# A change to a kernel

A Trainium2 kernel in raw Bass. Each change is traced through the code before it is run; then its result is given, and at the end why.

## The inputs

From the reference program:

~~~python
D_MODEL = 1024
BATCH = 1
SEQ = 256
DEPTH = 2
DEC_BATCH = 8
DEC_SEQ = 8
PAST_LEN = 2048
PAGE_SIZE = 128
N_RET_HEADS = 4
RET_DK = D_MODEL // N_RET_HEADS
RET_DV = 2 * RET_DK
RET_QK = N_RET_HEADS * RET_DK
RET_V = N_RET_HEADS * RET_DV
RET_CHUNK = 128
ROPE_BASE = 10000.0
D_CONV = D_MODEL
CONV_WIDTH = 31
D_FF = ((8 * D_MODEL // 3 + 255) // 256) * 256
N_IN = 2 * RET_QK + 2 * RET_V + 2 * D_CONV + 2 * D_MODEL
EPS = 1e-6
kernel_name = "retnet_conformer_gated_hybrid_step"
_drawn_inputs = setup_inputs
def setup_inputs(seed: int = 0) -> dict:
    key = jax.random.key(seed)
    ks = jax.random.split(key, 24)
    f32 = jnp.float32
    def nrm(k, shape, scale):
        return jax.random.normal(k, shape, f32) * scale
    def gain(k, shape):
        return 1.0 + 0.02 * jax.random.normal(k, shape, f32)
    return {
        "x_prompt": nrm(ks[0], (BATCH, SEQ, D_MODEL), 1.0),
        "x_sample": nrm(ks[1], (DEC_BATCH, DEC_SEQ, D_MODEL), 1.0),
        "state_ret": nrm(ks[2], (DEPTH, DEC_BATCH, N_RET_HEADS, RET_DK, RET_DV), 0.5),
        "state_conv": nrm(ks[3], (DEPTH, DEC_BATCH, CONV_WIDTH - 1, D_CONV), 0.5),
        "g_mix_pre": gain(ks[4], (DEPTH, D_MODEL)),
        "g_mix_post": gain(ks[5], (DEPTH, D_MODEL)),
        "g_ffn_pre": gain(ks[6], (DEPTH, D_MODEL)),
        "g_ffn_post": gain(ks[7], (DEPTH, D_MODEL)),
        "w_in": nrm(ks[8], (DEPTH, D_MODEL, N_IN), D_MODEL ** -0.5),
        "b_gate": nrm(ks[9], (DEPTH, 2 * D_MODEL), 0.02),
        "ret_gn_gain": gain(ks[10], (DEPTH, RET_V)),
        "w_ret_out": nrm(ks[11], (DEPTH, RET_V, D_MODEL), RET_V ** -0.5),
        "conv_w": nrm(ks[12], (DEPTH, CONV_WIDTH, D_CONV), CONV_WIDTH ** -0.5),
        "conv_b": nrm(ks[13], (DEPTH, D_CONV), 0.02),
        "conv_ln_g": gain(ks[14], (DEPTH, D_CONV)),
        "conv_ln_b": nrm(ks[15], (DEPTH, D_CONV), 0.02),
        "w_conv_out": nrm(ks[16], (DEPTH, D_CONV, D_MODEL), D_CONV ** -0.5),
        "w_o": nrm(ks[17], (DEPTH, D_MODEL, D_MODEL), D_MODEL ** -0.5),
        "w_ffn_gate": nrm(ks[18], (DEPTH, D_MODEL, D_FF), D_MODEL ** -0.5),
        "w_ffn_up": nrm(ks[19], (DEPTH, D_MODEL, D_FF), D_MODEL ** -0.5),
        "w_ffn_down": nrm(ks[20], (DEPTH, D_FF, D_MODEL), D_FF ** -0.5),
    }
def setup_inputs(seed=0):
    import zlib
    import numpy as np
    out = dict(_drawn_inputs(seed))
    spreads = {}
    factors = {'g_ffn_post': 3.184,
     'b_gate': 5.913,
     'ret_gn_gain': 3.303,
     'conv_ln_g': 2.692,
     'conv_ln_b': 3.048}
    for name, (base, spread) in spreads.items():
        noise = np.random.default_rng([zlib.crc32(name.encode()), seed]).standard_normal(out[name].shape)
        drawn = base * np.exp(spread * noise) if base else spread * noise
        out[name] = __import__('jax').numpy.asarray(drawn.astype(out[name].dtype))
    for name, factor in factors.items():
        out[name] = (out[name] * factor).astype(out[name].dtype)
    return out
~~~

## The kernel

This version passes the check below. Parts that the changes do not touch are left out, as marked.

~~~python
import itertools
import math
from contextlib import ExitStack
import numpy as np
import concourse.bass as bass
from concourse import mybir
F32 = mybir.dt.float32
F32R = mybir.dt.float32r
ALU = mybir.AluOpType
ACT = mybir.ActivationFunctionType
ds = bass.ds
P = 128
D = 1024
DEPTH = 2
SEQ = 256
DB, DS = 8, 8
PAST = 2048
T = SEQ + DB * DS
HEADS = 4
DK, DV = 256, 512
TAPS = 31
# ... lines 22 to 24 left out
KT = D // P
FT = FF // P
VT = HEADS * DV // P
UB = 8
RING = 4
SBUF_END = 229344
AHEAD = 3
U_CIN, U_HEAD, U_GB, U_RET, U_CO, U_WO, U_GU, U_DOWN, UNITS = 0, 16, 64, 72, 96, 104, 112, 156, 180
# ... lines 33 to 36 left out
RSTDS, RS_CONV, RS_POST, RS_FFN, RS_POST2 = 5, 1, 2, 3, 4
# ... lines 38 to 41 left out
FREE_PAIRS, H_TILES = 4, ((0, 1, 2), (3, 4, 5), (6, 7))
# ... lines 43 to 61 left out
    before = []
# ... lines 63 to 67 left out
QUADS, QUAD = 4, 4
# ... lines 69 to 73 left out
C_COS, C_SIN, C_MASK, C_KDEC, C_KS, C_KM, C_VS, C_VM, C_QDEC, C_CD, C_ID = 0, 320, 640, 2432, 2440, 2444, 2448, 2449, 2452, 2708, 2712
# ... lines 75 to 77 left out
G_MIXPRE, G_MIXPOST, G_FFNPRE, G_FFNPOST, G_GATE, G_RET, G_LNG, G_LNB, G_CB, G_CW = 0, 8, 16, 24, 32, 48, 64, 72, 80, 88
NPAR = G_CW + KT * TAPS
def program(nc, w, xin, consts, params, r_in, c_in, x_out, rp_out, rs_out, cp_out, cs_out):
    ctx = ExitStack()
    with ctx:
        def sem(name):
            return ctx.enter_context(nc.semaphore(name))
        at = [-(-nc.sbuf_base // 32) * 32]
        def sb(name, *shape, dtype=F32, offset=None):
            where = at[0] if offset is None else offset
            if offset is None:
                at[0] += -(-4 * math.prod(shape) // 32) * 32
            return nc.alloc_sbuf_tensor_at(name, [P, *shape], dtype, offset=where)
        wring = [sb(f"wring{i}", UB, P) for i in range(RING)]
        whi = [sb(f"whi{i}", UB, P, dtype=F32R) for i in range(RING)]
        wlo = [sb(f"wlo{i}", UB, P, dtype=F32R) for i in range(RING)]
# ... lines 94 to 99 left out
        sig = sb("sig", 4, T)
        tmp_at = at[0]
        tmp = sb("tmp", 4, T)
        con = sb("con", NCONST)
# ... lines 104 to 110 stand in the diff
        rs3, nm3 = sb("rs3", 3), sb("nm3", 3)
        sts = sb("sts", 2, P, dtype=F32R)
        sm = sb("sm", 2 * 4 * DS)
        shs = sb("shs", 2 * 4 * DS, dtype=F32R)
        qkv_at = at[0]
        qkv = sb("qkv", 8, T)
        sgb = sb("sgb", KT, T, offset=qkv_at)
        sq8 = sb("sq8", KT, T, offset=qkv_at)
        go_at = at[0]
        go = sb("go", VT, T)
        zhi = sb("zhi", KT, T, dtype=F32R, offset=go_at)
        zlo = sb("zlo", KT, T, dtype=F32R, offset=go_at + KT * T * 4)
        sqz = sb("sqz", KT, T, offset=go_at + KT * T * 4)
        uhi = sb("uhi", KT, T, dtype=F32R, offset=go_at)
        ulo = sb("ulo", KT, T, dtype=F32R, offset=go_at + KT * T * 4)
# ... lines 126 to 132 stand in the diff
        khs = sb("khs", 2, DK, dtype=F32R)
        vst = sb("vst", 2, DV, dtype=F32R)
        vhs = sb("vhs", 2, DV, dtype=F32R, offset=tmp_at)
        vtok = sb("vtok", 2, DV)
# ... lines 137 to 142 left out
        cw = sb("cw", KT * (1 + TAPS), offset=vdup_at)
# ... lines 144 to 146 left out
        past = sb("past", KT, DB, DS, offset=sg_at)
        ptap = sb("ptap", KT, DB, DS, offset=sg_at + KT * DB * DS * 4)
# ... lines 149 to 159 left out
        bank = [ctx.enter_context(nc.psum_tensor(f"bank{i}", [P, 512], F32)) for i in range(8)]
        aux = bank[4:7]
        X = bank[7]
# ... lines 163 to 166 left out
        lo_done = sem("lo_done")
        unit_done = sem("unit_done")
        aux_done = sem("aux_done")
        stat_done = sem("stat_done")
        sig_done = sem("sig_done")
        v_copied = sem("v_copied")
        sq_done = sem("sq_done")
        sq_paired = sem("sq_paired")
        x_halves = sem("x_halves")
        sq_halves = sem("sq_halves")
        ffn_up = sem("ffn_up")
        stat_read = sem("stat_read")
        rstd_done = sem("rstd_done")
        act_aux = sem("act_aux")
        zsig_done = sem("zsig_done")
        dve_aux = sem("dve_aux")
        memset_done = sem("memset_done")
        pad_zeroed = sem("pad_zeroed")
        gpre_loaded = sem("gpre_loaded")
        ux_hi, ux_ready, cin_step = sem("ux_hi"), sem("ux_ready"), sem("cin_step")
        h_value, h_hi, h_ready = sem("h_value"), sem("h_hi"), sem("h_ready")
        dup_ready, k_signed, v_signed = sem("dup_ready"), sem("k_signed"), sem("v_signed")
        bn_done, mv_done, ln_done, rs_done, nm_done, o_normed = (sem(n) for n in ("bn_done", "mv_done", "ln_done", "rs_done", "nm_done", "o_normed"))
        conv_sum = sem("conv_sum")
        g_hi, g_ready = sem("g_hi"), sem("g_ready")
        z_hi, z_ready = sem("z_hi"), sem("z_ready")
# ... lines 193 to 202 left out
        conv_norm = sem("conv_norm")
        ret_gated = sem("ret_gated")
        merge_step = sem("merge_step")
        y_copied = sem("y_copied")
        post_step = sem("post_step")
        ffn_step = sem("ffn_step")
        x_loaded, par_loaded, con_loaded = sem("x_loaded"), sem("par_loaded"), sem("con_loaded")
        u_loaded = sem("u_loaded")
        u_saved = sem("u_saved")
        cw_loaded = sem("cw_loaded")
        r_loaded = [sem(f"r_loaded{i}") for i in range(2)]
        r_stored = [sem(f"r_stored{i}") for i in range(2)]
        pst_stored = sem("pst_stored")
# ... lines 216 to 219 left out
            return sg if hd % 2 else sig
        def g_(c):
            return par[:, c:c + 1]
# ... lines 223 to 231 stand in the diff
                    sp.dma_start(wring[s][:, :, :], w[i * RING + s]).then_inc(w_ready[s], 16)
            for s in range(RING):
                sp.wait_ge(w_ready[s], (DEPTH * UNITS // RING + 1) * 16)
            for i, (k, n) in enumerate(MIX_GROUPS):
                sp.wait_ge(post_step, (DEPTH - 1) * POSTS + (POSTS0 + 2 * i + 2))
                sp.dma_start(x_out[:, k:k + n, :], x[:, k:k + n, :]).then_inc(x_stored, 16)
            sp.wait_ge(x_stored, len(MIX_GROUPS) * 16)
        @block.gpsimd
        def _(pool):
# ... lines 241 to 244 left out
            def past_taps(l, past, ptap, bias, weights, paced=False):
                weights = weights.rearrange("p (n k) -> p n k", n=KT)
                for k in range(PAD):
                    n = min(DS, PAD - k)
                    tap = weights[:, :, k:k + 1].rearrange("p n (b t) -> p n b t", b=1).to_broadcast([P, KT, DB, n])
                    if paced:
                        pool.wait_ge(unit_done, (l - 1) * UNITS + (U_GU + FFN_FIRST + k * TAP_UNITS // PAD))
                    if k:
                        pool.wait_ge(sample_conv_step, l * SAMPLE_OPS + 2 * k - 1)
                    pool.tensor_tensor(window(ptap if k else past, 0, n), window(us, k, n), tap, ALU.mult).then_inc(sample_conv_step, 1)
                    if k:
                        pool.wait_ge(sample_conv_step, l * SAMPLE_OPS + 2 * k)
                        pool.tensor_tensor(window(past, 0, n), window(past, 0, n), window(ptap, 0, n), ALU.add).then_inc(sample_conv_step, 1)
                bias = bias.rearrange("p (n b t) -> p n b t", b=1, t=1).to_broadcast([P, KT, DB, DS])
                pool.wait_ge(sample_conv_step, l * SAMPLE_OPS + PAST_OPS - 1)
                pool.tensor_tensor(window(us, 0, DS), past[:, :, :, :], bias, ALU.add).then_inc(sample_conv_step, 1)
            def new_taps(l, hd):
                weights = par[:, G_CW:G_CW + KT * TAPS].rearrange("p (n k) -> p n k", n=KT)
                out = acc[:, :, SEQ:T].rearrange("p n (b t) -> p n b t", b=DB)
                pool.wait_ge(unit_done, l * UNITS + U_HEAD + (hd + 1) * HEAD_UNITS + NEW_TAP_UNIT)
                for i in NEW_TAPS[hd]:
# ... lines 266 to 269 left out
                    pool.tensor_tensor(window(stap, 0, n), window(us, PAD, n), tap, ALU.mult).then_inc(sample_conv_step, 1)
# ... lines 271 to 298 left out
            def conv_pair_sum(l, pair):
# ... lines 300 to 304 left out
                else:
                    pool.wait_ge(sample_conv_step, (l + 1) * SAMPLE_OPS)
                a = acc[:, 0:2, :] if pair == 1 else pairs[:, :, :]
# ... lines 308 to 318 stand in the diff
                if l == 0:
# ... lines 320 to 326 stand in the diff
                pool.dma_start(cs_out[l], us[:, :, :, :]).then_inc(u_saved, 16)
                pool.wait_ge(u_saved, l * 32 + 32)
                for hd in range(HEADS - 1):
# ... lines 330 to 337 left out
                pool.wait_ge(sq_done, l * SQS + (SQ_CONV + KT))
# ... lines 339 to 341 left out
                if l + 1 < DEPTH:
                    pool.wait_ge(m_ready, l * 8 + 8)
                    load_past(l + 1)
                    pool.dma_start(cw[:, :], params[l + 1, :, G_CB:NPAR]).then_inc(cw_loaded, 16)
                    pool.wait_ge(u_loaded, l * 16 + 32)
                    pool.wait_ge(cw_loaded, l * 16 + 16)
                    past_taps(l + 1, past, ptap, cw[:, 0:KT], cw[:, KT:KT * (1 + TAPS)], paced=True)
# ... lines 349 to 355 stand in the diff
        def _(pe):
            def unit(l, q, j, g, rhs, k0=0, n=UB, start=True, stop=True, ready=None, between=None):
                pe.wait_ge(lo_done, l * UNITS + q * RING + (j + 1))
                for k in range(n):
                    if ready is not None:
                        ready(k0 + k)
                    hi, lo = rhs(k0 + k)
                    pe.matmul(bank[g][:, 0:T], whi[j][:, k, :], hi, start=start and k == 0, stop=False)
                    pe.matmul(bank[g][:, 0:T], whi[j][:, k, :], lo, start=False, stop=False)
                    mm = pe.matmul(bank[g][:, 0:T], wlo[j][:, k, :], hi, start=False, stop=stop and k == n - 1)
                    if k == n - 1:
                        mm.then_inc(unit_done, 1)
                    if between is not None:
                        between(k)
            def tile_of(hi, lo):
                return lambda k: (hi[:, k, :], lo[:, k, :])
            h_tile, u_tile = tile_of(hhi, hlo), tile_of(uhi, ulo)
            def first_units(l, q, rhs, hi_ready, ready, between=None):
                pe.wait_ge(lo_done, l * UNITS + (q * RING + AHEAD))
                for k in range(UB):
                    hi, lo = rhs(k)
                    hi_ready(k)
                    for j in range(AHEAD):
                        pe.matmul(bank[j][:, 0:T], whi[j][:, k, :], hi, start=(k == 0), stop=False)
                        pe.matmul(bank[j][:, 0:T], wlo[j][:, k, :], hi, start=False, stop=False)
                    ready(k)
                    for j in range(AHEAD):
                        mm = pe.matmul(bank[j][:, 0:T], whi[j][:, k, :], lo, start=False, stop=(k == UB - 1))
                        if k == UB - 1:
# ... lines 385 to 390 stand in the diff
            def square_mean(l, sq0, k):
                pe.wait_ge(sq_done, l * SQS + (sq0 + k + 1))
                return pe.matmul(X[:, 0:T], ones_d[:, :], sq8[:, k, :], start=False, stop=(k == KT - 1))
            def paired_square_mean(l, sub, i):
                pe.wait_ge(sq_paired, l * 6 + (3 * sub + i + 1))
                pe.matmul(X[:, 0:T], ones_d[:, :], sq8[:, 2 * i + 1, :], start=(i == 0), stop=False)
# ... lines 397 to 401 left out
            def stat(l, i, src, n, ones, sq=None, out=X):
                for k in range(n):
                    if sq is not None:
                        sq(k)
                    mm = pe.matmul(out[:, 0:T], ones[:, :], src(k), start=(k == 0), stop=(k == n - 1))
# ... lines 407 to 422 left out
            def early(l, hd, j, first=False):
                H = l * HEADS + hd
                ident = con[:, C_ID:C_ID + P]
                def value_rows(c):
                    for e in range(4):
                        mm = pe.transpose(aux[(A_V + c) % 3][:, e * P:(e + 1) * P], qkv[:, 4 + e, c * P:(c + 1) * P], ident)
                    mm.then_inc(aux_done, 1)
                if j == 8:
# ... lines 431 to 433 left out
                    for c in range(2):
                        for d in range(2):
                            mm = pe.transpose(aux[0][:, c * DK + d * P:c * DK + (d + 1) * P], qkv[:, 2 + d, c * P:(c + 1) * P], ident)
                    mm.then_inc(aux_done, 1)
                    pe.wait_ge(dup_ready, H * 6 + 2)
                    for g in range(2):
                        for d in range(2):
                            mm = pe.transpose(aux[1][:, g * DK + d * P:g * DK + (d + 1) * P], kdup[:, d, g, :], ident)
                    mm.then_inc(aux_done, 1)
                if j == 9:
# ... lines 444 to 449 left out
                    for g in range(2):
                        for d in range(2):
                            mm = pe.matmul(b[:, SEQ + P + 32 * g:SEQ + P + 32 * (g + 1)], kdup[:, d, g, :],
# ... lines 453 to 459 left out
                if j == 11:
                    pe.wait_ge(dup_ready, H * 6 + 6)
                    for g in range(2):
                        aux_free(H, A_VS + g)
                        for e in range(4):
                            mm = pe.transpose(aux[(A_VS + g) % 3][:, e * P:(e + 1) * P], vdup[:, e, g, :], ident)
                        mm.then_inc(aux_done, 1)
            def late_out(l, hd, p):
# ... lines 468 to 473 left out
                mm = pe.matmul(o[:, :], stm[:, p * P:(p + 1) * P], vtok[:, 0, :], start=True, stop=(p == 0))
                if p == 1:
                    mm = pe.matmul(o[:, :], stm[:, SEQ:SEQ + P], vtok[:, 1, :], start=False, stop=True)
# ... lines 477 to 483 left out
            def late_query(l, hd, q):
                pe.wait_ge(r_loaded[q % 2], (l * HEADS + hd) * 32 + (q // 2 + 1) * 16)
                for i in range(QUAD):
                    mm = pe.matmul(X[32 * i:32 * i + 2 * DS, :], qz[:, q % 2, q // 2 * QUAD + i, :], state[q % 2][:, i, :],
# ... lines 488 to 513 left out
            def late_prompt_state(l, hd, d):
# ... lines 515 to 517 left out
                for c in range(2):
                    mm = pe.matmul(ring(pos)[:, :], kdec[:, c, d * P:(d + 1) * P], vtok[:, c, :],
                                   start=(c == 0), stop=(c == 1))
                mm.then_inc(aux_done, 1)
# ... lines 522 to 537 left out
            def head(l, hd, first):
                H = l * HEADS + hd
                for j in range(HEAD_UNITS):
# ... lines 541 to 553 left out
                    unit(l, hd * 3 + (U_HEAD // RING + j // RING), j % RING, j % 4, h_tile,
                         between=None if first else lambda k: late(l, hd - 1, j, k))
                    early(l, hd, j, first)
            def h_read(l, k):
# ... lines 558 to 573 stand in the diff
                    return mm
                def x_both(k):
                    if k == 5:
                        x_half(0)
                    if k == 6:
                        x_half(1).then_inc(stat_done, 1)
# ... lines 580 to 603 stand in the diff
                    head(l, hd, False)
                for n in range(KT):
                    if n < 4:
                        pe.wait_ge(sg_ready, l * 16 + (13 + n))
# ... lines 608 to 612 left out
                    unit(l, u // RING, u % RING, n % 4, h_tile, between=lambda k: late(l, HEADS - 1, n, k))
                for n in range(KT):
# ... lines 615 to 621 left out
                    if n == 2:
                        pe.wait_ge(conv_sum, l * 7 + 4)
                        pe.matmul(X[:, 0:T], ones_d[:, :], pairs[:, 0, :], start=True, stop=True).then_inc(stat_done, 1)
# ... lines 625 to 632 left out
                    if n == 4:
                        pe.wait_ge(stat_read, l * STATS + (ST_CMEAN + 1))
                        pe.wait_ge(conv_sum, l * 7 + 7)
                        pe.matmul(X[:, 0:T], ones_d[:, :], sqz[:, 0, :], start=True, stop=True).then_inc(stat_done, 1)
# ... lines 637 to 648 left out
                for n in range(KT):
# ... lines 650 to 654 left out
                    unit(l, u // RING, u % RING, n % 4, h_tile,
                         ready=(lambda k: pe.wait_ge(m_ready, l * 8 + (k + 1))) if n == 0 else None,
                         between=lambda k: square_means(l, 0, SQ_POST, n, k))
                square_mean(l, SQ_POST, KT - 1).then_inc(stat_done, 1)
                keep_clock(12)
                def half_mean(i):
# ... lines 661 to 663 left out
                    for k in (4 * i, 4 * i + 1):
                        mm = pe.matmul(X[:, 0:T], ones_d[:, :], sq8[:, k, :], start=(k == 0), stop=(k == 5))
# ... lines 666 to 678 left out
                for n in range(KT):
# ... lines 680 to 683 left out
                    for p in range(3):
                        u = U_DOWN + 3 * n + p
                        unit(l, u // RING, u % RING, n % 4, tile_of(fhi, flo), k0=8 * p, n=min(8, FT - 8 * p),
                             start=(p == 0), stop=(p == 2),
                             ready=(lambda k: pe.wait_ge(f_ready, l * FT + (k + 1))) if n == 0 else None,
                             between=(lambda k: square_means(l, 1, SQ_POST2, n, k)) if p == 0 else None)
# ... lines 690 to 693 left out
        def _(act):
            def split(l, u):
                v = u + AHEAD
                s = v % RING
                act.wait_ge(w_ready[s], l * (UNITS // RING * 16) + (v // RING + 1) * 16)
                if v >= RING:
                    act.wait_ge(unit_done, l * UNITS + (v + 1 - RING))
                act.activation(whi[s][:, :, :], wring[s][:, :, :], ACT.Copy).then_inc(hi_done, 1)
            def gemm(l, u):
                act.wait_ge(unit_done, l * UNITS + (u + 1))
            def log_exp_table():
                act.preload_act_table_set("natural_log_exp_and_others")
# ... lines 706 to 756 left out
            def head(l, hd, first):
                H = l * HEADS + hd
                for j in range(HEAD_UNITS):
# ... lines 760 to 762 left out
                    if 4 <= j < 8:
# ... lines 764 to 766 left out
                        act.activation(qkv[:, j, :], bank[j % 4][:, 0:T], ACT.Copy).then_inc(v_copied, 1)
                    if j == 8:
                        act.wait_ge(rope_step, H * ROPES + ROPES)
                        act.wait_ge(v_copied, H * 4 + 4)
                        for t0, n, buf in ((2, 2, kdup), (4, 4, vdup)):
                            for i in range(n):
                                src = qkv[:, t0 + i, SEQ:T].rearrange("p (b o t) -> p b o t", b=DB, o=1).to_broadcast([P, DB, 4, DS])
                                act.activation(buf[:, i, :, :].rearrange("p g (b o t) -> p (g b) o t", b=4, o=4), src,
                                               ACT.Copy).then_inc(dup_ready, 1)
                    if j == 9:
                        act.wait_ge(aux_done, H * AUX_HEAD + (A_KTS + 1))
                        act.activation(khs[:, :, :], aux[1][:, :].rearrange("p (g d) -> p g d", g=2), ACT.Copy,
                                       scale=con[:, ds(hd + C_KS, 1)]).then_inc(k_signed, 1)
                    if j == 10:
                        act.wait_ge(sample_masked, H + 1)
                        act.activation(shs[:, :], sm[:, :], ACT.Copy, scale=col(C_SS, 1)).then_inc(score_signed, 1)
                    if j >= 8:
                        if first:
                            act.wait_ge(u_ready, l * 16 + (2 * (j - 4) + 2))
                        act.wait_ge(unit_done, l * UNITS + hd * HEAD_UNITS + (U_HEAD + j + 1))
                        act.activation(gates(hd)[:, j - 8, :], bank[j % 4][:, 0:T], ACT.Silu).then_inc(sg_ready, 1)
                    if j == 10:
                        for c in range(2):
                            act.wait_ge(aux_done, H * AUX_HEAD + (A_V + c + 1))
                            act.activation(vtok[:, c, :], aux[(A_V + c) % 3][:, :], ACT.Copy).then_inc(act_aux, 1)
                    if j == 11:
                        for g in range(2):
                            act.wait_ge(aux_done, H * AUX_HEAD + (A_VS + g + 1))
                            act.activation(vhs[:, g, :], aux[(A_VS + g) % 3][:, :], ACT.Copy, scale=col(C_VS, 1)).then_inc(v_signed, 1)
# ... lines 796 to 798 left out
            def squares_of_products(l, u0, ustep, sq0):
                for n in range(KT):
                    for p in range(ustep):
                        split(l, u0 + ustep * n + p)
                    act.wait_ge(unit_done, l * UNITS + (u0 + ustep * n + ustep))
                    act.activation(sq8[:, n, :], bank[n % 4][:, 0:T], ACT.Square).then_inc(sq_done, 1)
            def halves_of_h(l, tiles):
# ... lines 806 to 816 stand in the diff
            def half_of_z(l, k):
                act.wait_ge(conv_norm, l * 24 + (16 + k + 1))
                act.activation(zhi[:, k, :], acc[:, k, :], ACT.Copy).then_inc(z_hi, 1)
# ... lines 820 to 843 stand in the diff
                            act.wait_ge(u_ready, l * 16 + (2 * (n - 4) + 2))
                        gemm(l, U_CIN + 2 * n)
                        sigmoid(sig[:, n % 4, :], bank[(2 * n) % 4][:, 0:T])
                    split(l, U_CIN + 2 * n + 1)
# ... lines 848 to 852 left out
                for n in range(KT):
                    split(l, U_GB + n)
                    late(l, HEADS - 1, n, True)
                    gemm(l, U_GB + n)
                    sigmoid(sgb[:, n, :], bank[n % 4][:, 0:T], bias=g_(G_GATE + 8 + n))
                    if n >= 5:
                        c = n - 5
                        act.wait_ge(dve_aux, l * (HEADS * AUX_DVE) + AUX_DVE * (c + 1))
                        act.activation(ghi[:, 4 * c:4 * c + 4, :], go[:, 4 * c:4 * c + 4, :], ACT.Copy).then_inc(g_hi, 1)
                act.wait_ge(pst_stored, l * (HEADS * 16) + HEADS * 16)
                for j in range(4):
                    act.wait_ge(dve_aux, l * (HEADS * AUX_DVE) + (HEADS * AUX_DVE - 4 + j + 1))
                    act.activation(ghi[:, 12 + j, :], go[:, 12 + j, :], ACT.Copy).then_inc(g_hi, 1)
                for n in range(KT):
# ... lines 867 to 873 left out
                    if n == 2:
                        act.wait_ge(stat_done, l * STATS + (ST_CMEAN + 1))
                        act.activation(cmean[:, :], X[:, 0:T], ACT.Copy).then_inc(stat_read, 1)
                    if n == 3:
                        act.wait_ge(g_ready, l * 7 + 7)
                        for k in range(KT):
                            act.wait_ge(conv_norm, l * 24 + (k + 1))
                            act.activation(sqz[:, k, :], acc[:, k, :], ACT.Square).then_inc(sq_done, 1)
# ... lines 882 to 902 left out
                act.wait_ge(stat_done, l * STATS + (ST_POST + 1))
                rsqrt(l, X[:, 0:T], ST_POST, RS_POST)
                for i, (k0, n) in enumerate(MIX_GROUPS):
                    act.wait_ge(post_step, l * POSTS + (2 * i + 2))
                    for k in range(k0, k0 + n):
                        act.activation(hhi[:, k, :], x[:, k, :], ACT.Copy, scale=g_(G_FFNPRE + k)).then_inc(h_hi, 1)
                    for k in range(k0, k0 + n):
                        act.activation(sq8[:, k, :], x[:, k, :], ACT.Square).then_inc(sq_done, 1)
                act.wait_ge(stat_done, l * STATS + (ST_FFN + 1))
                rsqrt(l, X[:, 0:T], ST_FFN, RS_FFN)
                def f_half(n):
                    act.wait_ge(ffn_step, l * (2 * FT) + (2 * n + 2))
                    act.activation(fhi[:, n, :], tmp[:, n % 4, :], ACT.Copy).then_inc(f_hi, 1)
                split(l, U_GU + 1)
                for n in range(FT):
                    if n:
                        split(l, U_GU + 2 * n)
# ... lines 920 to 923 left out
                    if n:
                        split(l, U_GU + 2 * n + 1)
                f_half(FT - 1)
                log_exp_table()
                squares_of_products(l, U_DOWN, 3, SQ_POST2)
# ... lines 929 to 939 stand in the diff
        def _(dve):
            def lower(dst, value, hi):
                return dve.tensor_tensor(dst, value, hi.bitcast(F32), ALU.subtract)
            def split(l, u, hd=0):
                v = u + AHEAD
                s = v % RING
                if isinstance(hd, int):
                    dve.wait_ge(hi_done, l * UNITS + (v + 1 + hd * HEAD_UNITS))
                else:
                    dve.wait_ge(hi_done, l * UNITS + hd * HEAD_UNITS + (v + 1))
                lower(wlo[s][:, :, :], wring[s][:, :, :], whi[s][:, :, :]).then_inc(lo_done, 1)
            def h_value_of(l, k):
                dve.scalar_tensor_tensor(out=acc[:, k, :], in0=x[:, k, :], scalar=g_(G_MIXPRE + k), in1=rstd[:, :],
                                         op0=ALU.mult, op1=ALU.mult).then_inc(h_value, 1)
# ... lines 954 to 968 stand in the diff
                    tap = g_(G_CW + n * TAPS + k)
                    out, src = acc[:, n, 0:SEQ], up[:, n, k:k + SEQ]
                    if k == 0:
                        dve.tensor_scalar(out, src, tap, g_(G_CB + n), ALU.mult, ALU.add).then_inc(conv_step, 1)
                    else:
                        dve.wait_ge(conv_step, l * (KT * CONVS) + pair * (2 * CONVS) + (2 * (k - 1) + i + 1))
                        dve.scalar_tensor_tensor(out=out, in0=src, scalar=tap, in1=out, op0=ALU.mult, op1=ALU.add).then_inc(conv_step, 1)
            taps_done = [itertools.count() for l in range(DEPTH)]
# ... lines 977 to 979 left out
            def rope(l, hd, i, first):
# ... lines 981 to 983 left out
                dve.wait_ge(unit_done, l * UNITS + hd * HEAD_UNITS + (U_HEAD + 2 * i + 2))
# ... lines 985 to 987 left out
                for n, (a, b) in enumerate(((x1, cos), (x2, sin), (x1, sin), (x2, cos))):
                    dve.tensor_tensor(tmp[:, n, :], a, b, ALU.mult).then_inc(rope_step, 1)
                dve.wait_ge(rope_step, base + 2)
                dve.tensor_tensor(qkv[:, 2 * i, :], tmp[:, 0, :], tmp[:, 1, :], ALU.subtract).then_inc(rope_step, 1)
                dve.wait_ge(rope_step, base + 4)
                dve.tensor_tensor(qkv[:, 2 * i + 1, :], tmp[:, 2, :], tmp[:, 3, :], ALU.add).then_inc(rope_step, 1)
            def update(l, hd, i):
# ... lines 995 to 997 left out
                dve.scalar_tensor_tensor(out=st, in0=st, scalar=con[:, ds(hd + C_CD, 1)], in1=ring(pos)[:, :],
                                         op0=ALU.mult, op1=ALU.add).then_inc(dve_aux, 1)
# ... lines 1000 to 1085 left out
            def stacked_scores(l, hd):
                dve.wait_ge(score_signed, l * HEADS + hd + 1)
                if l or hd:
                    dve.wait_ge(stat_done, (l * HEADS + hd - 1) // HEADS * STATS + ((hd - 1) % HEADS + (ST_X + 1)))
# ... lines 1090 to 1123 left out
            dve.memset(sts[:, :, :].bitcast(F32), 0.0)
            dve.memset(ones_d[:, :], 1.0 / D).then_inc(memset_done, 1)
            dve.memset(eps[:, :], EPS).then_inc(memset_done, 1)
            def x_squares(l, i):
# ... lines 1128 to 1150 stand in the diff
                        if n == FREE_PAIRS - 1:
                            for k in H_TILES[n - 1]:
                                h_low_of(l, k)
                        dve.wait_ge(unit_done, l * UNITS + (U_CIN + 2 * n + 1))
                        dve.tensor_tensor(sig[:, n % 4, :], bank[(2 * n) % 4][:, 0:T], rstd[:, :], ALU.mult).then_inc(cin_step, 1)
                    split(l, U_CIN + 2 * n + 1)
                    dve.wait_ge(unit_done, l * UNITS + (U_CIN + 2 * n + 2))
# ... lines 1158 to 1164 stand in the diff
                    dve.tensor_tensor(us[:, n, :, PAD:PAD + DS], b[:, SEQ:T].rearrange("p (b t) -> p b t", b=DB),
                                      s[:, SEQ:T].rearrange("p (b t) -> p b t", b=DB), ALU.mult).then_inc(u_ready, 1)
                    if free and n < len(H_TILES):
                        for k in H_TILES[n]:
                            h_value_of(l, k)
                        if n:
                            for k in H_TILES[n - 1]:
                                h_low_of(l, k)
# ... lines 1173 to 1176 left out
                dve.wait_ge(con_loaded, 16)
# ... lines 1178 to 1259 left out
                def x_group(l, step, k, n):
                    y = tmp[:, k % 4:k % 4 + n, :]
                    scale = rstd[:, :].rearrange("p (o t) -> p o t", o=1).to_broadcast([P, n, T])
# ... lines 1263 to 1265 left out
                def x_low(k):
                    dve.wait_ge(h_hi, l * 16 + (8 + k + 1))
                    dve.scalar_tensor_tensor(out=hlo[:, k, :], in0=x[:, k, :], scalar=g_(G_FFNPRE + k), in1=hhi[:, k, :].bitcast(F32),
                                             op0=ALU.mult, op1=ALU.subtract).then_inc(h_ready, 1)
                def add_squares(i):
                    dve.wait_ge(sq_done, l * SQS + (SQ_FFN + 4 * i + 4))
# ... lines 1272 to 1285 left out
                dve.wait_ge(rstd_done, l * RSTDS + (RS_FFN + 1))
                for n in range(FT):
                    if n:
                        split(l, U_GU + 2 * n)
                    b = (2 * n) % 4
                    dve.wait_ge(unit_done, l * UNITS + (U_GU + 2 * n + 1))
                    dve.tensor_tensor(sig[:, n % 4, :], bank[b][:, 0:T], rstd[:, :], ALU.mult).then_inc(ffn_step, 1)
                    if n:
                        ffn_low(n - 1)
                        split(l, U_GU + 2 * n + 1)
                    dve.wait_ge(unit_done, l * UNITS + (U_GU + 2 * n + 2))
                    if n >= 4:
                        dve.wait_ge(f_ready, l * FT + (n - 3))
                    dve.tensor_tensor(tmp[:, n % 4, :], bank[b + 1][:, 0:T], rstd[:, :], ALU.mult).then_inc(ffn_up, 1)
                    dve.wait_ge(ffn_up, l * FT + (n + 1))
                    dve.wait_ge(sig_done, l * SIGS + (SIG_GATE + n + 1))
# ... lines 1302 to 1311 stand in the diff
                        continue
                    for low in LOWS[i]:
# ... lines 1314 to 1320 stand in the diff
    c = np.zeros((P, NCONST), np.float32)
    half = DK // 2
    freqs = (np.float32(10000.0) ** (-np.arange(half, dtype=np.float32) / np.float32(half))).astype(np.float32)
    pos = np.concatenate([np.arange(SEQ), np.tile(PAST + np.arange(DS), DB)]).astype(np.float32)
    ang = (pos[None, :] * freqs[:, None]).astype(np.float32).astype(np.float64)
    c[:, C_COS:C_COS + T], c[:, C_SIN:C_SIN + T] = np.cos(ang), np.sin(ang)
    scale = DK ** -0.5
    p = np.arange(P)
    for h in range(HEADS):
        g = float(np.log1p(-np.exp2(-5.0 - h)))
        j, i = p[:, None], np.arange(SEQ)[None, :]
        m = np.where(i >= j, np.exp(g * np.maximum(i - j, 0)), 0.0) * scale
# ... lines 1333 to 1373 left out
def kernel(x_prompt, x_sample, state_ret, state_conv, g_mix_pre, g_mix_post, g_ffn_pre, g_ffn_post, w_in, b_gate,
# ... lines 1375 to 1380 left out
    params = np.concatenate(
# ... lines 1382 to 1410 left out
~~~

## The check

Each version is built for the chip and then run in the instruction-level simulator with its race detector on. The run must end, and the outputs must be finite and agree with the reference within bounds. A version can fail by a data race, a semaphore race, a deadlock, NaN or inf, wrong values, a read of memory that it has not written, or a refusal by the build. The simulator fills memory that was never written with NaN and refuses most reads of bytes that still belong to an earlier tile. The race detector takes semaphore waits and drains, with what follows from them, as order. Queue order serves between TensorE's matmuls and transposes, except in the row-tile case below; on another engine it does not order a compute instruction's write after an earlier compute instruction's read, whatever the distance. It also counts as data races, when nothing orders them, two engines on one PSUM bank and 32-partition quadrant, reads included; two matmuls from different row tiles of one tiling mode into one bank and quadrant; and two Pool instructions in which different Q7 cores both read or both write the same 16 partitions, the cores being counted from each operand's start partition. A wait on an engine's compute instruction covers its earlier compute instructions. Most reads of SBUF or PSUM bytes last written under another tensor's name are refused, padding included.

## Change 1, to the kernel above

~~~diff
--- before.py
+++ after.py
@@ -104,7 +104,7 @@
         par = sb("par", NPAR)
         ones_d = sb("ones_d", P)
         eps = sb("eps", 1)
-        gpre = sb("gpre", KT)
+        gpre = sb("gpre", DEPTH, KT)
         qz = sb("qz", 2, DB, 2 * DS)
         bn = sb("bn", 3, 6)
         mv = sb("mv", 3, 2)
@@ -126,7 +126,6 @@
         up_at = at[0]
         up = sb("up", KT, SEQ + PAD)
         stap = sb("stap", KT, DB, DS, offset=go_at + (HEADS - 1) * 4 * T * 4)
-        past0 = sb("past0", KT, DB, DS, offset=go_at + (HEADS - 1) * 4 * T * 4 + KT * DB * DS * 4)
         head_at = at[0]
         kdec = sb("kdec", 2, DK)
         kst = sb("kst", 2, DK, dtype=F32R)
@@ -223,9 +222,10 @@
         block = ctx.enter_context(nc.Block())
         @block.sync
         def _(sp):
-            sp.dma_start(x[:, :, :], xin).then_inc(x_loaded, 16)
             for s in range(RING):
                 sp.dma_start(wring[s][:, :, :], w[s]).then_inc(w_ready[s], 16)
+                if s < 2:
+                    sp.dma_start(x[:, 4 * s:4 * s + 4, :], xin[:, 4 * s:4 * s + 4, :]).then_inc(x_loaded, 16)
             with sp.Fori(1, DEPTH * UNITS // RING + 1) as i:
                 for s in range(RING):
                     sp.wait_ge(lo_done, i * RING + (s + 1 - RING))
@@ -308,11 +308,12 @@
                 pool.tensor_tensor(pairs[:, :, :], a, acc[:, 2 * pair:2 * pair + 2, :], ALU.add).then_inc(conv_sum, 1)
             def load_past(l):
                 pool.dma_start(us[:, :, :, :], c_in[l]).then_inc(u_loaded, 16)
+            pool.dma_start(gpre[:, 0, :], params[0, :, G_MIXPRE:G_MIXPRE + KT]).then_inc(gpre_loaded, 16)
             pool.dma_start(par[:, :], params[0]).then_inc(par_loaded, 16)
             pool.wait_ge(w_ready[1], 16)
             load_past(0)
             pool.dma_start(con[:, :], consts).then_inc(con_loaded, 16)
-            pool.dma_start(gpre[:, :], params[1, :, G_MIXPRE:G_MIXPRE + KT]).then_inc(gpre_loaded, 16)
+            pool.dma_start(gpre[:, 1, :], params[1, :, G_MIXPRE:G_MIXPRE + KT]).then_inc(gpre_loaded, 16)
             for l in range(DEPTH):
                 for q in range(2):
                     load(l, q)
@@ -320,7 +321,7 @@
                     pool.wait_ge(par_loaded, 16)
                     pool.wait_ge(u_loaded, 16)
                     pool.wait_ge(h_ready, KT)
-                    past_taps(0, past0, stap, par[:, G_CB:G_CW], par[:, G_CW:NPAR])
+                    past_taps(0, past, ptap, par[:, G_CB:G_CW], par[:, G_CW:NPAR])
                 pool.wait_ge(u_ready, l * 16 + 16)
                 pool.dma_start(cp_out[l], up[:, :, :]).then_inc(u_saved, 16)
                 pool.wait_ge(sample_conv_step, l * SAMPLE_OPS + PAST_OPS)
@@ -349,7 +350,7 @@
                 pool.wait_ge(unit_done, l * UNITS + UNITS)
                 pool.wait_ge(y_copied, l * 16 + 16)
                 pool.dma_start(par[:, :], params[l + 1]).then_inc(par_loaded, 16)
-            pool.wait_ge(gpre_loaded, 16)
+            pool.wait_ge(gpre_loaded, 32)
             pool.wait_ge(par_loaded, (DEPTH + 1) * 16)
             pool.wait_ge(pst_stored, DEPTH * HEADS * 16)
         @block.tensor
@@ -385,6 +386,16 @@
                             mm.then_inc(unit_done, 1)
                     if between is not None:
                         between(k)
+            def opening_half(j, k0):
+                pe.wait_ge(lo_done, j + 1)
+                for k in range(k0, k0 + UB // 2):
+                    pe.wait_ge(ux_hi, k + 1)
+                    pe.matmul(bank[j][:, 0:T], whi[j][:, k, :], uhi[:, k, :], start=(k == 0), stop=False)
+                    pe.matmul(bank[j][:, 0:T], wlo[j][:, k, :], uhi[:, k, :], start=False, stop=False)
+                    pe.wait_ge(ux_ready, k + 1)
+                    mm = pe.matmul(bank[j][:, 0:T], whi[j][:, k, :], ulo[:, k, :], start=False, stop=(k == UB - 1))
+                if k == UB - 1:
+                    mm.then_inc(unit_done, 1)
             def keep_clock(n):
                 for i in range(n):
                     pe.matmul(aux[0][:, 0:P], ones_d[:, :], ones_d[:, :], start=True, stop=True)
@@ -558,16 +569,9 @@
                 pe.wait_ge(h_ready, l * 16 + (k + 1))
             pe.wait_ge(memset_done, 2)
             for l in range(DEPTH):
-                if l == 0:
-                    keep_clock(18)
-                    for k in (0, 1, 4, 5):
-                        pe.wait_ge(x_halves, k // 4 + 1)
-                        mm = pe.matmul(X[:, 0:T], ones_d[:, :], sq8[:, k, :], start=(k == 0), stop=(k == 5))
-                    mm.then_inc(stat_done, 1)
-                    keep_clock(12)
                 def x_half(i):
                     pe.wait_ge(x_halves, l * 2 + (i + 1))
-                    if i == 0:
+                    if l and i == 0:
                         pe.wait_ge(stat_read, l * STATS)
                     for k in (4 * i, 4 * i + 1):
                         mm = pe.matmul(X[:, 0:T], ones_d[:, :], sq8[:, k, :], start=(k == 0), stop=(k == 5))
@@ -580,24 +584,24 @@
                 def cin_round(i, rhs, scaled=True):
                     for j in range(4):
                         if not scaled:
-                            pe.wait_ge(cin_step, (l - 1) * (2 * FREE_PAIRS) + (4 * (i - 1) + j + 1))
+                            pe.wait_ge(cin_step, l * (2 * FREE_PAIRS) + (4 * (i - 1) + j + 1))
                         elif j % 2 == 0:
                             pe.wait_ge(sig_done, l * SIGS + i * 2 + (j // 2 - 1))
                         else:
                             pe.wait_ge(u_ready, l * 16 + i * 4 + (j - 3))
                         unit(l, i, j, j, rhs)
                 if l == 0:
-                    first_units(l, 0, h_tile, lambda k: pe.wait_ge(h_hi, l * 16 + (k + 1)), lambda k: h_read(l, k))
-                    unit(l, 0, AHEAD, AHEAD, h_tile)
-                    with pe.Fori(1, 4) as i:
-                        cin_round(i, h_tile)
+                    keep_clock(13)
+                    for j, k0 in ((0, 0), (1, 0), (0, 4), (1, 4)):
+                        opening_half(j, k0)
+                    unit(l, 0, 2, 2, u_tile, between=x_both)
                 else:
-                    first_units(l, 0, u_tile, lambda k: pe.wait_ge(ux_hi, (l - 1) * KT + (k + 1)), lambda k: pe.wait_ge(ux_ready, (l - 1) * KT + (k + 1)), between=x_both)
-                    unit(l, 0, AHEAD, AHEAD, u_tile)
-                    cin_round(1, u_tile, scaled=False)
-                    pe.wait_ge(h_ready, l * 16 + KT)
-                    cin_round(2, h_tile, scaled=False)
-                    cin_round(3, h_tile)
+                    first_units(l, 0, u_tile, lambda k: pe.wait_ge(ux_hi, l * KT + (k + 1)), lambda k: pe.wait_ge(ux_ready, l * KT + (k + 1)), between=x_both)
+                unit(l, 0, AHEAD, AHEAD, u_tile)
+                cin_round(1, u_tile, scaled=False)
+                pe.wait_ge(h_ready, l * 16 + KT)
+                cin_round(2, h_tile, scaled=False)
+                cin_round(3, h_tile)
                 pe.wait_ge(con_loaded, 16)
                 head(l, 0, True)
                 for hd in range(1, HEADS):
@@ -806,11 +810,6 @@
                 for k in tiles:
                     act.wait_ge(h_value, l * 8 + (k + 1))
                     act.activation(hhi[:, k, :], acc[:, k, :], ACT.Copy).then_inc(h_hi, 1)
-            log_exp_table()
-            act.wait_ge(x_loaded, 16)
-            for k in range(KT):
-                act.activation(sq8[:, k, :], x[:, k, :], ACT.Square).then_inc(sq_done, 1)
-            act.wait_ge(memset_done, 2)
             def merged_half(l, n):
                 act.wait_ge(merge_step, l * 16 + (2 * n + 2))
                 act.activation(hhi[:, n, :], acc2[:, n, :], ACT.Copy).then_inc(m_hi, 1)
@@ -820,24 +819,31 @@
             def first_split(s):
                 act.wait_ge(w_ready[s], 16)
                 act.activation(whi[s][:, :, :], wring[s][:, :, :], ACT.Copy).then_inc(hi_done, 1)
-            for s in range(AHEAD - 1):
-                first_split(s)
+            def opening_halves(k0):
+                act.wait_ge(x_loaded, 16 * (k0 // 4 + 1))
+                for k in range(k0, k0 + 4):
+                    act.activation(uhi[:, k, :], x[:, k, :], ACT.Copy, scale=gpre[:, 0, k:k + 1]).then_inc(ux_hi, 1)
+            log_exp_table()
+            first_split(0)
+            act.wait_ge(gpre_loaded, 16)
+            opening_halves(0)
+            first_split(1)
+            opening_halves(4)
+            first_split(2)
+            for k in range(KT):
+                act.activation(sq8[:, k, :], x[:, k, :], ACT.Square).then_inc(sq_done, 1)
+            act.wait_ge(memset_done, 2)
             for l in range(DEPTH):
-                if l:
-                    split(l, U_CIN)
+                split(l, U_CIN)
                 act.wait_ge(stat_done, l * STATS + 1)
                 rsqrt(l, X[:, 0:T], 0, 0)
-                if l == 0:
-                    first_split(AHEAD - 1)
-                if l == 0:
-                    halves_of_h(l, range(KT))
                 for n in range(KT):
-                    if l == 0 or n:
+                    if n:
                         split(l, U_CIN + 2 * n)
-                    if l and 0 < n <= len(H_TILES):
+                    if 0 < n <= len(H_TILES):
                         halves_of_h(l, H_TILES[n - 1])
-                    if l and n < FREE_PAIRS:
-                        act.wait_ge(cin_step, (l - 1) * (2 * FREE_PAIRS) + (2 * n + 1))
+                    if n < FREE_PAIRS:
+                        act.wait_ge(cin_step, l * (2 * FREE_PAIRS) + (2 * n + 1))
                         sigmoid(sig[:, n % 4, :], sig[:, n % 4, :])
                     else:
                         if n >= 4:
@@ -929,11 +935,11 @@
                 act.wait_ge(stat_done, l * STATS + (ST_POST2 + 1))
                 rsqrt(l, X[:, 0:T], ST_POST2, RS_POST2)
                 if l + 1 < DEPTH:
-                    act.wait_ge(gpre_loaded, 16)
+                    act.wait_ge(gpre_loaded, 32)
                     for i, (k0, n) in enumerate(MIX_GROUPS):
                         act.wait_ge(post_step, l * POSTS + (POSTS0 + 2 * i + 2))
                         for k in range(k0, k0 + n):
-                            act.activation(uhi[:, k, :], x[:, k, :], ACT.Copy, scale=gpre[:, k:k + 1]).then_inc(ux_hi, 1)
+                            act.activation(uhi[:, k, :], x[:, k, :], ACT.Copy, scale=gpre[:, l + 1, k:k + 1]).then_inc(ux_hi, 1)
                         for k in range(k0, k0 + n):
                             act.activation(sq8[:, k, :], x[:, k, :], ACT.Square).then_inc(sq_done, 1)
         @block.vector
@@ -954,15 +960,10 @@
             def h_low_of(l, k):
                 dve.wait_ge(h_hi, l * 16 + (k + 1))
                 lower(hlo[:, k, :], acc[:, k, :], hhi[:, k, :]).then_inc(h_ready, 1)
-            def normalised(l):
-                dve.wait_ge(rstd_done, l * RSTDS + 1)
-                for k in range(KT + 1):
-                    if k < KT:
-                        h_value_of(l, k)
-                    if k == 0:
-                        first_split(AHEAD - 1)
-                    if k >= 1:
-                        h_low_of(l, k - 1)
+            def ux_low(l, k):
+                dve.wait_ge(ux_hi, l * KT + (k + 1))
+                dve.scalar_tensor_tensor(out=ulo[:, k, :], in0=x[:, k, :], scalar=gpre[:, l, k:k + 1], in1=uhi[:, k, :].bitcast(F32),
+                                         op0=ALU.mult, op1=ALU.subtract).then_inc(ux_ready, 1)
             def conv_tap(l, pair, k):
                 for i in range(2):
                     n = pair * 2 + i
@@ -1128,23 +1129,26 @@
                 dve.wait_ge(sq_done, l * SQS + (4 * i + 4))
                 dve.tensor_tensor(sq8[:, 4 * i:4 * i + 2, :], sq8[:, 4 * i:4 * i + 2, :], sq8[:, 4 * i + 2:4 * i + 4, :],
                                   ALU.add).then_inc(x_halves, 1)
-            for i in range(2):
-                x_squares(0, i)
             def first_split(s):
                 dve.wait_ge(hi_done, s + 1)
                 lower(wlo[s][:, :, :], wring[s][:, :, :], whi[s][:, :, :]).then_inc(lo_done, 1)
-            for s in range(AHEAD - 1):
-                first_split(s)
+            first_split(0)
+            for k in range(4):
+                ux_low(0, k)
+            first_split(1)
+            for k in range(4, KT):
+                ux_low(0, k)
+            first_split(2)
+            for i in range(2):
+                x_squares(0, i)
             for l in range(DEPTH):
                 dve.wait_ge(par_loaded, l * 16 + 16)
-                if l == 0:
-                    normalised(l)
                 dve.memset(up[:, :, 0:PAD], 0.0).then_inc(pad_zeroed, 1)
                 dve.wait_ge(u_loaded, l * 16 + 16)
                 dve.wait_ge(pad_zeroed, l + 1)
                 for n in range(KT):
                     split(l, U_CIN + 2 * n)
-                    free = l > 0 and n < FREE_PAIRS
+                    free = n < FREE_PAIRS
                     if free:
                         if n == 0:
                             dve.wait_ge(rstd_done, l * RSTDS + 1)
@@ -1158,7 +1162,7 @@
                     b, s = bank[(2 * n + 1) % 4], sig[:, n % 4, :]
                     if free:
                         dve.tensor_tensor(tmp[:, n % 4, :], b[:, 0:T], rstd[:, :], ALU.mult).then_inc(cin_step, 1)
-                        dve.wait_ge(cin_step, (l - 1) * (2 * FREE_PAIRS) + (2 * n + 2))
+                        dve.wait_ge(cin_step, l * (2 * FREE_PAIRS) + (2 * n + 2))
                         b = tmp[:, n % 4, :]
                     dve.wait_ge(sig_done, l * SIGS + (n + 1))
                     dve.tensor_tensor(up[:, n, PAD:PAD + SEQ], b[:, 0:SEQ], s[:, 0:SEQ], ALU.mult).then_inc(u_ready, 1)
@@ -1302,10 +1306,6 @@
                     dve.tensor_tensor(tmp[:, n % 4, :], tmp[:, n % 4, :], sig[:, n % 4, :], ALU.mult).then_inc(ffn_step, 1)
                 ffn_low(FT - 1)
                 post(1, RS_POST2, SQ_POST2, G_FFNPOST, U_DOWN, 3)
-                def ux_low(k):
-                    dve.wait_ge(ux_hi, l * KT + (k + 1))
-                    dve.scalar_tensor_tensor(out=ulo[:, k, :], in0=x[:, k, :], scalar=gpre[:, k:k + 1], in1=uhi[:, k, :].bitcast(F32),
-                                             op0=ALU.mult, op1=ALU.subtract).then_inc(ux_ready, 1)
                 for i, (k, n) in enumerate(MIX_GROUPS):
                     x_group(l, POSTS0 + 2 * i, k, n)
                     if l + 1 == DEPTH:
@@ -1314,7 +1314,7 @@
                         if low == 7:
                             for half in range(2):
                                 x_squares(l + 1, half)
-                        ux_low(low)
+                        ux_low(l + 1, low)
                 dve.wait_ge(post_step, l * POSTS + POSTS)
                 dve.wait_ge(sample_conv_step, l * NEW_OPS + (SAMPLE_OPS + PAST_OPS))
 def constants():
~~~

### Trace

1. The hunks in order.
- `gpre` grows from `[KT]` to `[DEPTH, KT]`, 32 to 64 bytes per partition.
- `past0` (2048 bytes inside `go`) is dropped.
- SP: the single `x` load becomes two half loads of four tiles each, both on `x_loaded`, issued after `w[0]` and `w[1]`.
- Pool: a new DMA fills `gpre[:, 0, :]`. The one for `gpre[:, 1, :]` stays, and both are on `gpre_loaded`. Layer 0's `past_taps` now uses `past`/`ptap` at `sg_at`. The last wait becomes 32.
- PE: `opening_half` is added (banks 0, 1). The statistic block of layer 0 is removed and `x_both` runs inside unit 2 (bank 2, X). The `cin_step`, `ux_hi` and `ux_ready` counts shift by a layer.
- ACT: `opening_halves` fills `uhi`, waiting on `gpre_loaded` and `x_loaded`. Squares come later, and the free-pair path is used for l=0.
- DVE: `normalised` is removed, `ux_low(l, k)` is hoisted, and `free` also holds for l=0.

2. The growth of `gpre` is 32 bytes and the total cannot be formed from the printed lines. `past0` was an alias, so its removal frees nothing. `gpre[:, 0, k:k + 1]` is a [P,1] fp32 SBUF scale, legal for ACT and as a DVE pointer scalar.

3. Weights at the opening. ACT `first_split(0..2)` brings `hi_done` to 3, and `split(0, 0)` uses v=3, s=3, waits `w_ready[3] >= 16` and brings it to 4. DVE `first_split(s)` waits 1, 2, 3, then its `split(0, 0)` waits 4. `lo_done` goes 1, 2, 3, 4. PE `opening_half(j, k0)` waits `lo_done` 1 and 2, unit 2 waits 3 and unit 3 waits 4. The counts agree.

4. Does the opening deadlock? PE needs `lo_done` 1 and `ux_hi`/`ux_ready` 1..4, then `lo_done` 2 for bank 1, k 0..3, then k 4..7. ACT's order is split 0, halves 0..3, split 1, halves 4..7, split 2, squares. DVE's order matches it, with lows after each split. `x_squares(0, 0)` waits `sq_done` 4 and `(0, 1)` waits 8; ACT's eight squares depend on nothing from PE. Unit 2 calls `x_half(0)` after k=5 and `x_half(1)` after k=6, waiting `x_halves` 1 and 2. DVE gives these before `par_loaded`. ACT then reaches `stat_done >= 1` after its `split(l, U_CIN)`. No cycle appears.

5. PSUM in `opening_half`: bank 0 starts at k=0, is left while bank 1 starts, and resumes with `start=False`. The `start` flag clears one bank only, so bank 1's start does not touch bank 0. `stop` and the `unit_done` increment come at k=7, so `unit_done` reaches 1 and 2 in order. `keep_clock` uses `aux[0]`, another bank. Closed.

6. `cin_step` now counts 8 per layer from 0. For l=0, round 1 waits 1..4 and round 2 waits 5..8, while DVE gives 2 per n for n=0..3. `cin_step >= 1` protects bank 0, read at n=0. Round 3 uses `sig_done` i*2+(j//2-1) = 5, 6 and `u_ready` 10, 12: the consumers of n=4, 5 in the old numbering. Before round 2, `h_ready >= 8` is needed: DVE makes `h_low_of` for tiles 0..2 at n=1, 3..5 at n=2, and 6, 7 at n=3 before its wait on unit 7. Units 4..7 belong to round 1, so there is no cycle.

7. `uhi` and `ulo` together cover 16·T floats, all of `go`. The old `past0` and `stap` lay over tiles 12 up, which is `ulo[4..]`, so moving layer 0's past sum away is needed. `new_taps` still uses `stap`, after `unit_done` of head units, hence after the last `u_tile` matmul (unit 7). Closed.

8. Is `past` at `sg_at` free in layer 0? It needs 2·2048 = 4096 bytes and `sg` of [4, T] would hold 5120. ACT first writes `gates(1)` at head 1, j=8, with no printed wait on `sample_conv_step`. An order could come through Pool, which passes `past_taps` and waits `PAST_OPS` before the loop that presumably issues later state loads awaited by `late_query`. Those deciding lines (330 to 337, and the `late` table) are left out; this stays open.

9. The new loads of `x`. SP issues:
`sp.dma_start(x[:, 4 * s:4 * s + 4, :], xin[...]).then_inc(x_loaded, 16)` for s=0 and s=1.
Between them stands only the issue of `w[1]`, with no wait. ACT does `act.wait_ge(x_loaded, 16 * (k0 // 4 + 1))`: 16 for tiles 0..3, 32 for 4..7. Can 16 be met without the first half having landed? Each DMA contributes 16 as separate completions of its engines. The Trainium skill's DMA page states that two DMAs in flight sharing a semaphore let the later one's early completions fill the earlier one's count, and that completion is not FIFO per issuing engine. With, say, 12 increments from half 0 and 4 from half 1, the wait passes while part of `x[:, 0:4, :]` is missing. No other wait on ACT separates them: `w_ready[0]` belongs to another DMA, and `w_ready[1]` is only waited on later. The wait for 32 is sound, the wait for 16 is not.

10. The same for `gpre_loaded`. Pool issues `gpre[:, 0, :]`, then `par`, then waits `w_ready[1] >= 16`, then `u_loaded`'s DMA, `con`, and `gpre[:, 1, :]`. ACT waits `gpre_loaded >= 16` before `opening_halves(0)`. `w_ready[1]` is the weight DMA of SP and says nothing about the first `gpre` DMA, nor has ACT's wait been passed by then. Both can be in flight, so the value 16 can be a mixture. The wait for 32 before layer 1 is sound.

11. Do the old counters show the same habit? `x_stored` and `u_saved` are waited at their full totals, `w_ready[s]` and `r_loaded[i]` are per slot, and in the visible lines `load_past(1)` follows a wait on `m_ready`, far behind the use of `u_loaded` 16. Before the change, `x_loaded` had one DMA and `gpre_loaded` one. The partial waits of steps 9 and 10 are new.

12. Weighing. The arithmetic of the new opening, its banks and its dependence order close. The `sg` placement is open on hidden lines. The waits for 16 on `gpre_loaded` and on `x_loaded` can each be met by increments of two unordered DMAs, whatever the schedule, and they come at the very start. The forecast is a semaphore race at those waits; the stale data read behind them is the same fault seen from the other side.

Verdict before the run: it fails with a semaphore race (chance of passing: 14 in 100).

### Result

The version failed with a semaphore race.

~~~text
SemaphoreRace: Activation (I-9515) waits for semaphore $163 x_loaded >= 16, which can be met by SP (I-121) (incremented it to 16) and also by SP (I-123) (incremented it to 32): on hardware the wait may pass after either.
~~~

## Trying a fix

Step 9 of the trace found this fault: I-121 and I-123 are the half loads on `x_loaded`, for s=0 and s=1. Step 10's twin, `gpre_loaded >= 16`, is mended too. The halves get a semaphore each, so both stay in flight; Pool waits before it issues its second `gpre` load.

~~~diff
--- before.py
+++ after.py
@@ -207,4 +207,5 @@
         ffn_step = sem("ffn_step")
         x_loaded, par_loaded, con_loaded = sem("x_loaded"), sem("par_loaded"), sem("con_loaded")
+        x_tail_loaded = sem("x_tail_loaded")
         u_loaded = sem("u_loaded")
         u_saved = sem("u_saved")
@@ -226,5 +227,5 @@
                 sp.dma_start(wring[s][:, :, :], w[s]).then_inc(w_ready[s], 16)
                 if s < 2:
-                    sp.dma_start(x[:, 4 * s:4 * s + 4, :], xin[:, 4 * s:4 * s + 4, :]).then_inc(x_loaded, 16)
+                    sp.dma_start(x[:, 4 * s:4 * s + 4, :], xin[:, 4 * s:4 * s + 4, :]).then_inc(x_tail_loaded if s else x_loaded, 16)
             with sp.Fori(1, DEPTH * UNITS // RING + 1) as i:
                 for s in range(RING):
@@ -314,4 +315,5 @@
             load_past(0)
             pool.dma_start(con[:, :], consts).then_inc(con_loaded, 16)
+            pool.wait_ge(gpre_loaded, 16)
             pool.dma_start(gpre[:, 1, :], params[1, :, G_MIXPRE:G_MIXPRE + KT]).then_inc(gpre_loaded, 16)
             for l in range(DEPTH):
@@ -821,5 +823,5 @@
                 act.activation(whi[s][:, :, :], wring[s][:, :, :], ACT.Copy).then_inc(hi_done, 1)
             def opening_halves(k0):
-                act.wait_ge(x_loaded, 16 * (k0 // 4 + 1))
+                act.wait_ge(x_tail_loaded if k0 else x_loaded, 16)
                 for k in range(k0, k0 + 4):
                     act.activation(uhi[:, k, :], x[:, k, :], ACT.Copy, scale=gpre[:, 0, k:k + 1]).then_inc(ux_hi, 1)
~~~

Each half of `x` now fills its own count of 16. The second `gpre` load is ordered after the 16 increments that ACT counts, so the waits for 32 stay right. The new Pool wait depends only on a load already issued and cannot deadlock. One more semaphore is needed. The main risk is the fault left open in step 8: `past` and `ptap` at `sg_at` may race with the gate writes of head 1, which depends on left-out lines. Chance of passing: 70 in 100.

The patched version passed the check.

The run confirms that the `x_loaded` race is gone and that no other fault is reported; the patched version was not run on a chip. The patch cures the fault and keeps both half loads unordered. `pool.wait_ge(gpre_loaded, 16)` gives up the overlap of the two `gpre` loads and holds back Pool's later work, where a semaphore for each load would not. No run tested that line alone.

## Why change 1 failed

The deciding rule is the one that step 9 takes from the Trainium skill's DMA page: completion is not FIFO per issuing engine, and DMAs in flight on one semaphore can fill each other's count. In the passing kernel one DMA loaded all of `x`, so 16 was its whole count.

A chip could be harmed too: `uhi` and the product behind `ulo` could come from stale `x`. That was not run.

The trace in hindsight. The forecast was right, and step 9 decided it.

Step 10's "nor has ACT's wait been passed by then" is false as a fact. Nothing in the failing version orders ACT's wait for 16 against Pool's issue of `gpre[:, 1, :]` either way. Step 12's "whatever the schedule" is too strong for that reason, and for `x_loaded` as well: if ACT passes its wait before the later DMA is issued, no mixture arises.

The `gpre_loaded` hazard follows from the code but is not in the message. The patched version lacks it, because Pool waits for the first load before it issues the second.

Step 11 calls `r_loaded[i]` per slot, though PE waits `(q // 2 + 1) * 16` within a head's 32. What orders those loads is left out, so that closure rested on unseen lines. Step 11 also says that `u_saved` is waited at its full total. At `l = 0` the wait is for 32 of the 64 that two layers add. It is sound because Pool itself waits there before it issues the next layer's saves.

Step 8's doubt over `past` is settled for the checker: the patched version keeps that placement and passed.

To carry over. When one load is split into several DMAs, or a second DMA joins an existing semaphore, check each wait below the new total: unless the later DMA is issued only after that wait is met, or after the increments that it counts have arrived, raise the wait to the new total or give each DMA its own semaphore.
